# A change to a kernel

A Trainium2 kernel in Tile. Each change is traced through the code before it is run; then its result is given, and at the end why.

## The inputs

From the reference program:

~~~python
D_MODEL = 1024
BATCH = 1
SEQ = 1024
DEPTH = 1
MLA_HEADS = 8
MLA_Q_RANK = 384
MLA_KV_RANK = 256
MLA_NOPE = 64
MLA_ROPE = 32
MLA_V = 64
MLA_WIDTH = MLA_HEADS * MLA_V
ROPE_THETA = 10000.0
Q_BLOCK = 128
GLA_HEADS = 4
GLA_HEAD_K = 64
GLA_HEAD_V = 128
GLA_DK = GLA_HEADS * GLA_HEAD_K
GLA_DV = GLA_HEADS * GLA_HEAD_V
GLA_GATE_RANK = 16
GLA_GATE_NORMALIZER = 16.0
GLA_CHUNK = 64
PLE_DIM = 256
EPS = 1e-6
IN_SPLITS = (
    MLA_Q_RANK,
    MLA_KV_RANK,
    MLA_ROPE,
    MLA_WIDTH,
    GLA_DK,
    GLA_DK,
    GLA_DV,
    GLA_GATE_RANK,
    GLA_DV,
    D_MODEL,
    D_MODEL,
)
IN_WIDTH = sum(IN_SPLITS)
kernel_name = 'hybrid_mla_gla_gated_merge_ple'
_drawn_inputs = setup_inputs
def setup_inputs(seed: int = 0) -> dict:
    key = jax.random.key(seed)
    ks = jax.random.split(key, 24)
    f32 = jnp.float32
    def w(k, shape, fan_in):
        return jax.random.normal(k, shape, f32) * (fan_in ** -0.5)
    def gain(k, shape):
        return 1.0 + 0.02 * jax.random.normal(k, shape, f32)
    x = jax.random.normal(ks[0], (BATCH, SEQ, D_MODEL), f32)
    p = jax.random.normal(ks[1], (DEPTH, BATCH, SEQ, PLE_DIM), f32)
    offs = jax.random.randint(ks[2], (BATCH, 1), 0, 4096, dtype=jnp.int32)
    positions = offs + jnp.arange(SEQ, dtype=jnp.int32)[None, :]
    return {
        'x': x,
        'p': p,
        'positions': positions,
        'norm_in_g': gain(ks[3], (DEPTH, D_MODEL)),
        'w_in': w(ks[4], (DEPTH, D_MODEL, IN_WIDTH), D_MODEL),
        'q_norm_g': gain(ks[5], (DEPTH, MLA_Q_RANK)),
        'w_uq': w(ks[6], (DEPTH, MLA_Q_RANK, MLA_HEADS * (MLA_NOPE + MLA_ROPE)), MLA_Q_RANK),
        'kv_norm_g': gain(ks[7], (DEPTH, MLA_KV_RANK)),
        'w_ukv': w(ks[8], (DEPTH, MLA_KV_RANK, MLA_HEADS * (MLA_NOPE + MLA_V)), MLA_KV_RANK),
        'w_gk_up': w(ks[9], (DEPTH, GLA_GATE_RANK, GLA_DK), GLA_GATE_RANK),
        'b_gk': 0.1 * jax.random.normal(ks[10], (DEPTH, GLA_DK), f32),
        'gla_norm_g': gain(ks[11], (DEPTH, GLA_HEAD_V)),
        'w_mla_br': w(ks[12], (DEPTH, MLA_WIDTH, D_MODEL), MLA_WIDTH),
        'w_gla_br': w(ks[13], (DEPTH, GLA_DV, D_MODEL), GLA_DV),
        'w_out': w(ks[14], (DEPTH, D_MODEL, D_MODEL), D_MODEL),
        'w_ple': w(ks[15], (DEPTH, PLE_DIM, D_MODEL), PLE_DIM),
        'ple_norm_g': gain(ks[16], (DEPTH, D_MODEL)),
        'ple_gate_norm_g': gain(ks[17], (DEPTH, D_MODEL)),
        'w_ple_gate': w(ks[18], (DEPTH, D_MODEL, D_MODEL), D_MODEL),
        'final_norm_g': gain(ks[19], (D_MODEL,)),
    }
def setup_inputs(seed=0):
    import zlib
    import numpy as np
    out = dict(_drawn_inputs(seed))
    spreads = {}
    factors = {'norm_in_g': 4.885,
     'q_norm_g': 8.0,
     'kv_norm_g': 8.0,
     'b_gk': 4.464,
     'gla_norm_g': 29.001,
     'ple_norm_g': 50.168,
     'ple_gate_norm_g': 64.0,
     'final_norm_g': 8.024}
    for name, (base, spread) in spreads.items():
        noise = np.random.default_rng([zlib.crc32(name.encode()), seed]).standard_normal(out[name].shape)
        drawn = base * np.exp(spread * noise) if base else spread * noise
        out[name] = __import__('jax').numpy.asarray(drawn.astype(out[name].dtype))
    for name, factor in factors.items():
        out[name] = (out[name] * factor).astype(out[name].dtype)
    return out
~~~

## The kernel

This version passes the check below. Parts that the changes do not touch are left out, as marked.

~~~python
import math
import numpy as np
import concourse.bass as bass
import concourse.tile as tile
from concourse import mybir
F32 = mybir.dt.float32
F32R = mybir.dt.float32r
I32 = mybir.dt.int32
AF = mybir.ActivationFunctionType
ALU = mybir.AluOpType
PSUM = bass.MemoryType.PSUM
DRAM = bass.MemoryType.DRAM
P = 128
S = 1024
D = 1024
HALF = 512
# ... lines 17 to 24 stand in the diff
NVEC = 40
C_ID, C_GM, C_CM, C_RST, C_FREQ, C_SGN = 0, 128, 256, 1280, 1792, 1793
NCST = 1795
MAGIC = 12582912.0
TWO_PI = 2.0 * math.pi
def _pieces(v):
    a = np.float64(v)
    out = []
    for _ in range(2):
        m, e = math.frexp(a)
        p = math.ldexp(round(math.ldexp(m, 12)), e - 12)
        out.append(p)
        a = a - p
    out.append(float(np.float32(a)))
    return out
def hybrid_kernel(tc, a, out):
    nc = tc.nc
    from contextlib import ExitStack
    with ExitStack() as ctx:
        sp = ctx.enter_context(tc.tile_pool(name="slots", bufs=1))
        cp = ctx.enter_context(tc.tile_pool(name="cst", bufs=1))
        tp = ctx.enter_context(tc.tile_pool(name="tmp", bufs=NTMP))
        sm = ctx.enter_context(tc.tile_pool(name="small", bufs=4))
        dr = ctx.enter_context(tc.tile_pool(name="scratch", bufs=1, space=DRAM))
# ... lines 49 to 55 left out
        def alloc(dt=F32, name="t"):
            i = free.pop(0)
            t = pools[i >= NSLOT].tile([P, S], dt, tag=f"s{i}", name=uid(name))
            held[id(t)] = (i, t)
            return t
        def drop(*ts):
            for t in ts:
                if id(t) in held:
                    i, _ = held.pop(id(t))
                    free.append(i)
        def big(dt, name):
            return sp.tile([P, 8 * S], dt, tag="big", name=name)
        def t2(name, dt=F32):
            return tp.tile([P, HALF], dt, tag="t2", name=uid(name))
        def small(name, w, dt=F32, bufs=4):
            return sm.tile([P, w], dt, tag=f"{name}{w}", name=uid(name), bufs=bufs)
        def f(t):
            return t.bitcast(F32)
        def hs(h):
            return slice(h * HALF, (h + 1) * HALF)
        ident = cp.tile([P, P], F32, name="ident")
        ones = cp.tile([P, P], F32, name="ones")
        wm0 = cp.tile([P, NVEC + 128], F32, name="wm0")
# ... lines 79 to 86 left out
        def col(c):
            return vec[:, c : c + 1]
        def psum_pool(tags, ps):
            def get(tag, name="ps"):
                w, bufs = tags[tag]
                return ps.tile([P, w], F32, tag=tag, name=uid(name), bufs=bufs)
            return get
        def split(dst_hi, dst_lo, src, eng=None):
            nc.scalar.activation(dst_hi, src, AF.Copy)
            (eng or nc.vector).tensor_tensor(dst_lo, src, f(dst_hi), op=ALU.subtract)
        def split_gain(dst_hi, dst_lo, src, g):
            nc.scalar.activation(dst_hi, src, AF.Copy, scale=g)
            nc.vector.scalar_tensor_tensor(dst_lo, src, g, f(dst_hi), op0=ALU.mult, op1=ALU.subtract)
        def load_w(src, w, eng=None):
            raw = alloc(F32, "wr")
            nc.sync.dma_start(raw[:, :w], src)
            hi = alloc(F32R, "wh")
            lo = hi[:, HALF:S] if w <= HALF else alloc(F32R, "wl")
# ... lines 105 to 107 left out
        def mm3(ps, lh, ll, rh, rl, first, last, more=False):
            nc.tensor.matmul(ps, lh, rh, start=first, stop=False, skip_group_check=more)
            nc.tensor.matmul(ps, lh, rl, start=False, stop=False, skip_group_check=more)
            nc.tensor.matmul(ps, ll, rh, start=False, stop=last, skip_group_check=more)
        def halves(xh, xl):
            return lambda kt, h: (xh[kt][:, hs(h)], xl[kt][:, hs(h)])
        def pair(t):
            return t[:, 0:HALF], t[:, HALF:S]
        def bank(get, hi, lo, w, c0, kts, x, h, evict, tag="d"):
            ps = get(tag, "d")
            n = len(kts)
            for i, kt in enumerate(kts):
                c = slice(c0 + kt * w, c0 + kt * w + w)
                mm3(ps[:w], hi[:, c], lo[:, c], *x(kt, h), i == 0, i == n - 1)
            evict(h, ps)
        def stream(get, jobs, x, primed=None, ahead=1, order=None):
            order = order or [(n, h) for n in range(len(jobs)) for h in range(2)]
            ws, todo = {}, list(dict.fromkeys(n for n, _ in order))
            if primed:
                ws[todo.pop(0)] = primed
            def fetch():
                if todo:
                    n = todo.pop(0)
                    ws[n] = load_w(jobs[n][0], jobs[n][1] * jobs[n][2])
            while len(ws) < ahead:
                fetch()
            yield
            left = dict.fromkeys(range(len(jobs)), 2)
            for n, h in order:
                src, w, nk, evict = jobs[n]
                if left[n] == 2:
                    fetch()
                bank(get, *ws[n], w, 0, range(nk), x, h, evict)
                left[n] -= 1
# ... lines 142 to 158 stand in the diff
                    sums[n] = alloc(F32, "ws")
                s1, s2 = sums[n][:, :W], sums[n][:, W:]
                ws[n, j] = alloc(F32R, "sw")
                if j == 0:
                    nc.gpsimd.tensor_tensor(s1, a21, a22, op=ALU.add)
                    nc.gpsimd.tensor_tensor(s2, s1, a11, op=ALU.subtract)
                    nc.gpsimd.tensor_tensor(a21, a11, a21, op=ALU.subtract)
# ... lines 166 to 187 stand in the diff
                elif j == 1:
                    st["v"] = t2("v")
                    nc.vector.tensor_tensor(st["v"], st["b"], st["e"], op=ALU.add)
                elif j == 3:
                    w_, z = t2("w"), t2("z22")
                    st["u"] = w_
# ... lines 194 to 220 stand in the diff
            nc.vector.tensor_scalar(v, ss, 1.0 / n, EPS, op0=ALU.mult, op1=ALU.add)
            yi = small("ny", w, I32)
            nc.vector.tensor_scalar(yi, v.bitcast(I32), 1, None, op0=ALU.logical_shift_right)
            nc.vector.tensor_scalar(yi, yi, -1, 1597463007, op0=ALU.mult, op1=ALU.add)
            y = yi.bitcast(F32)
            for it in range(3):
# ... lines 227 to 230 left out
                nc.vector.scalar_tensor_tensor(o, t, 1.5, y, op0=ALU.add, op1=ALU.mult)
                y = o
        def newton1(dst, s1, s2, n):
            v = small("mv", 1)
            nc.vector.tensor_scalar(v, s1, s2, 0.5 / n, op0=ALU.add, op1=ALU.mult)
            yi = small("my", 1, I32)
            nc.vector.tensor_scalar(yi, v.bitcast(I32), 1, None, op0=ALU.logical_shift_right)
            nc.vector.tensor_scalar(yi, yi, -1, 1593268703 - 2**31, op0=ALU.mult, op1=ALU.add)
# ... lines 239 to 245 left out
        def rstd_rows(get, tag, acc, n, r):
            pr = get(tag, "ss")
# ... lines 248 to 250 left out
        def rstd_parts(r):
            rh, rl = small("rh", 8, F32R, bufs=2), small("rl", 8, bufs=2)
            nc.scalar.activation(rh, r, AF.Copy)
            nc.vector.tensor_tensor(rl, r, f(rh), op=ALU.subtract)
            return f(rh), rl
        def rstd_bcast(get, tag, parts, h):
            pb = get(tag, "rb")[:, :HALF]
            for i, r in enumerate(parts):
                dg = t2("dg", F32R)
                nc.vector.tensor_tensor(
                    dg.rearrange("p (t c) -> p t c", c=P),
                    ident.unsqueeze(1).to_broadcast([P, 4, P]),
# ... lines 263 to 267 left out
        d_e = [dr.tile([P, S], F32, name=f"d_e{m}") for m in range(8)]
        d_gm = [dr.tile([P, S], F32, name=f"d_gm{m}") for m in range(4)]
        d_ta = [dr.tile([P, S], F32, name=f"d_ta{m}") for m in range(8)]
# ... lines 271 to 276 stand in the diff
        def job(i, evict):
            return (a["w_in"][i * P : (i + 1) * P, :], P, 8, evict)
        rb = alloc(F32, "rb")
        kr = alloc(F32, "kr")
        gqkv = big(F32, "gqkv")
        gq = [gqkv[:, t * S : (t + 1) * S] for t in range(2)]
        gk = [gqkv[:, (2 + t) * S : (3 + t) * S] for t in range(2)]
# ... lines 284 to 290 stand in the diff
                def ev(h, ps):
                    nc.vector.scalar_tensor_tensor(gq[t][:, hs(h)], ps, 0.125, rb[:, hs(h)], op0=ALU.mult, op1=ALU.mult)
                return ev
            def ev_k(t):
# ... lines 295 to 302 stand in the diff
            nc.sync.dma_start(wm0, a["w_misc"][:, 0 : NVEC + 128])
            xq, xT = [[], []], []
# ... lines 305 to 351 stand in the diff
            gcst = alloc(F32, "gcst")
            nc.sync.dma_start(gcst[:, 0:HALF], a["cst"][:, C_RST : C_RST + HALF])
            nc.sync.dma_start(gcst[64:128, HALF : HALF + 256], a["w_gk_up"])
            rst = gcst[:, 0:HALF]
            wg = alloc(F32R, "wg")
            up, up_h, up_l, wgk = gcst[64:128, HALF : HALF + 256], wg[64:128, 0:256], wg[64:128, 256:512], wg[64:128, 512:768]
            split(up_h, up_l, up)
            for r, part in enumerate((up_h, up_l, up_h, up_l)):
                nc.sync.dma_start(f(wgk[16 * r : 16 * r + 16]), f(part[16 * r : 16 * r + 16]))
            gci = alloc(I32, "gci")
            nc.sync.dma_start(gci[:, :HALF], a["cmask"])
            gm16 = f(gci[:, HALF : HALF + P])
            nc.sync.dma_start(gm16, a["cst"][:, C_GM : C_GM + P])
            glow = alloc(F32R, "glow")
            nc.scalar.activation(glow[64:128], kr[64:128], AF.Copy)
            nc.vector.tensor_tensor(glow[96:128], kr[96:128], f(glow[96:128]), op=ALU.subtract)
            bt = [alloc(F32, f"b{t}") for t in range(2)]
            order = [(h, t) for h in range(2) for t in range(2)]
# ... lines 370 to 385 left out
            cs = [alloc(F32, "cs") for _ in range(2)]
            def rope_tables():
# ... lines 388 to 390 left out
                ang = alloc(F32, "ang")
# ... lines 392 to 394 left out
                kk = alloc(F32, "kk")
                for step in (2048.0, 1.0):
                    yield
                    nc.vector.tensor_scalar(kk, ang, 1.0 / (TWO_PI * step), MAGIC, op0=ALU.mult, op1=ALU.add)
                    nc.vector.tensor_scalar(kk, kk, MAGIC, None, op0=ALU.subtract)
                    for c in _pieces(TWO_PI * step):
                        yield
                        nc.vector.scalar_tensor_tensor(ang, kk, -c, ang, op0=ALU.mult, op1=ALU.add)
                pi_f = 3.1415925
                nc.vector.tensor_scalar(ang, ang, pi_f, -pi_f, op0=ALU.min, op1=ALU.max)
                nc.scalar.activation(cs[0], ang, AF.Sin, scale=0.5)
                nc.scalar.activation(cs[1], ang, AF.Sin, scale=fs[:, 1:2])
                nc.scalar.activation(kk[32:64], ang[32:64], AF.Sin, scale=fs[32:64, 2:3])
                nc.vector.tensor_tensor(cs[0], cs[0], cs[0], op=ALU.mult)
                yield
                nc.vector.tensor_scalar(cs[0], cs[0], -2.0, 1.0, op0=ALU.mult, op1=ALU.add)
                nc.vector.tensor_tensor(kr[0:32], kr[0:32], cs[0][0:32], op=ALU.mult)
                nc.vector.tensor_tensor(kk[0:32], kr[32:64], kk[32:64], op=ALU.mult)
                yield
                nc.vector.tensor_tensor(kr[0:32], kr[0:32], kk[0:32], op=ALU.add)
# ... lines 415 to 421 stand in the diff
            wv += [load_w(a["w_gv"][:, j * S : (j + 1) * S], S) for j in range(2, 4)]
            for tb in range(8):
                ps = get("d", "gv")
                for kt in range(8):
                    hi, lo = wv[kt // 2]
                    c = slice((kt % 2) * HALF, (kt % 2 + 1) * HALF)
                    xs = slice(tb % 4 * P, (tb % 4 + 1) * P)
                    xh_, xl_ = xin(kt, tb // 4)
                    mm3(ps, xh_[:, xs], xl_[:, xs], hi[:, c], lo[:, c], kt == 0, kt == 7)
                nc.scalar.activation(vtok(tb), ps, AF.Copy, scale=rx[:, tb : tb + 1])
                for _ in range(2):
                    next(rope, None)
            for hi, lo in wv:
                drop(hi, lo)
# ... lines 436 to 442 stand in the diff
                return gp.tile([P, P], F32, tag=f"st{t}", name=uid("st"), bufs=6)
            sg = [alloc(F32, f"sg{m}") for m in range(4)]
            getF = [get]
            def get_fill(*x):
                return getF[0](*x)
            def scaled(h, ps):
                z = t2("z")
                nc.vector.tensor_tensor(z, ps, rb[:, hs(h)], op=ALU.mult)
                return z
            def halved(h, ps):
                z = t2("z")
                nc.vector.scalar_tensor_tensor(z, ps, 0.5, rb[:, hs(h)], op0=ALU.mult, op1=ALU.mult)
                return z
            def ev_gg(m):
                def ev(h, ps):
                    z, th = halved(h, ps), t2("th")
                    nc.scalar.activation(th, z, AF.Tanh)
                    nc.vector.scalar_tensor_tensor(sg[m][:, hs(h)], th, 1.0, z, op0=ALU.add, op1=ALU.mult)
# ... lines 461 to 475 left out
            def ev_c(nm, n):
                lat[nm] = ([None] * n, [None])
                def of(j):
                    def ev(h, ps):
                        raw, acc_ = lat[nm]
# ... lines 481 to 500 left out
            def gla(t, h):
# ... lines 502 to 516 left out
                def rows(hd):
                    return slice(64 * hd, 64 * hd + 64)
                def cross(L, lt, rt):
                    for c in range(4):
                        for hd in range(2):
                            cs = slice(c * P, (c + 1) * P)
# ... lines 523 to 543 left out
                for c in range(4):
                    tb = 4 * h + c
                    for hd in range(2):
                        e0 = (2 * t + hd) * P
# ... lines 548 to 554 left out
                states = []
# ... lines 556 to 565 left out
                qe = g2("qe")
# ... lines 567 to 569 left out
                at = alloc(F32, "at")
                L = get("L", "L16")
# ... lines 572 to 604 left out
                for i, B in enumerate((8, 4, 2)):
                    r_ = level(B)
                    L = get("L", f"L{B}")
                    cross(L, r_, r_)
                    put(L, i)
                    yield
                dd, rq, rk = g2("dd"), g2("rq"), g2("rk")
                def v2(x):
                    return x.rearrange("p (n two) -> p n two", two=2)
# ... lines 614 to 621 left out
                nc.vector.tensor_tensor(v2(rk)[:, :, 1], v2(k)[:, :, 1], dd[:, 256:512], op=ALU.mult)
                L = get("L", "L1")
                cross(L, rk, rq)
                put(L, 3)
# ... lines 626 to 658 stand in the diff
                        nc.scalar.activation(junk[:, cs], os_[:, cs], AF.Square, accum_out=ss[:, hd * 4 + c : hd * 4 + c + 1])
                    oss.append(os_)
                drop(at)
                yield
# ... lines 663 to 665 left out
                for hd in range(2):
                    m = 2 * t + hd
                    os_ = oss[hd]
                    o4 = os_.rearrange("p (c n) -> p c n", c=4)
                    nc.gpsimd.tensor_tensor(o4, o4, rs[:, hd * 4 : hd * 4 + 4].unsqueeze(2).to_broadcast([P, 4, P]), op=ALU.mult)
                    pt = get("u", "oT")
# ... lines 672 to 678 stand in the diff
            jobs += [job(W_MA + m, ev_t(d_ta[m])) for m in range(5)]
            order = [(n, h) for n in range(12) for h in range(2)] + [(12, 1), (12, 0)]
            fill = stream(get_fill, jobs, xin, order=order)
            next(fill)
            def chain(t):
# ... lines 684 to 693 stand in the diff
        with tc.tile_pool(name="psS", bufs=1, space=PSUM) as psS:
            get = psum_pool({"d": (HALF, 4), "w": (HALF, 4)}, psS)
            getF[0] = get
            def tile_of(i, ev):
                return a["w_in"][i * P : (i + 1) * P, :], ev
            ts = [tile_of(W_MA + m, ev_t(d_ta[m])) for m in range(5, 8)]
            ts += [tile_of(W_MB, ev_t(d_tb[0]))]
            ts += [tile_of(W_CKV + j, ev_ckv(j)) for j in range(2)]
            ts += [tile_of(W_CQ + j, ev_cq(j)) for j in range(3)]
# ... lines 703 to 713 stand in the diff
                    nc.scalar.activation(r[n], r[n], AF.Copy, scale=col(V_IN + i + 4 * n))
                x11, x12, x21, x22 = (r[n][:, hs(h)] for n in range(2) for h in range(2))
                for q_ in tq:
                    q_.append(alloc(F32R, "tq"))
                nc.gpsimd.tensor_tensor(x11, x12, x11, op=ALU.subtract)
                nc.vector.tensor_tensor(x12, x22, x12, op=ALU.subtract)
                nc.gpsimd.tensor_tensor(x22, x22, x11, op=ALU.subtract)
                nc.vector.tensor_tensor(x21, x21, x22, op=ALU.subtract)
# ... lines 722 to 736 stand in the diff
                pass
            for q in range(7 * len(jobs)):
                next(pairs)
                j = q - 7 * (len(jobs) - 1)
                if j >= 0:
                    drop(*xs[j])
                if j == 3:
                    sg = [alloc(F32, f"sg{m}") for m in range(4)]
                    oh, ol = [], []
                    for m in range(4):
                        nc.sync.dma_start(sg[m], d_sg[m])
                        oh.append(alloc(F32R, "oh"))
                        ol.append(alloc(F32R, "ol"))
                        split(oh[m], ol[m], sg[m])
                        drop(sg[m])
            drop(rb)
            def finish_latent(get, t1_, t2_, nm, nfeat, gcol):
                raw, (acc_,) = lat[nm]
                n = len(raw)
# ... lines 756 to 760 left out
                for h in range(2):
                    pb = rstd_bcast(get, t2_, parts, h)
                    for j in range(n):
                        xs = raw[j][:, hs(h)]
                        nc.vector.scalar_tensor_tensor(xs, xs, col(gcol + j), pb, op0=ALU.mult, op1=ALU.mult)
                        split(ch[j][:, hs(h)], cl[j][:, hs(h)], xs)
                return ch, cl
            getB = []
            def ev_yb(m):
                def ev(h, ps):
                    tb_ = t2("tb")
                    nc.sync.dma_start(tb_, d_tb[m][:, hs(h)])
                    nc.vector.scalar_tensor_tensor(tb_, tb_, 1.0, ps, op0=ALU.add, op1=ALU.mult)
                    nc.sync.dma_start(d_zb[m][:, hs(h)], tb_)
                return ev
            yb = stream(lambda *x: getB[0](*x), [(a["w_gla_br"][m * P : (m + 1) * P, :], P, 4, ev_yb(m)) for m in range(8)], halves(oh, ol))
            kvh, kvl = finish_latent(get, "d", "d", "ckv", 256, V_KV)
            next(yb)
        with tc.tile_pool(name="psB", bufs=1, space=PSUM) as psB:
            get = psum_pool({"d": (HALF, 4), "S": (HALF, 3), "o": (HALF, 1)}, psB)
# ... lines 781 to 786 stand in the diff
            qh, ql = finish_latent(get, "o", "S", "cq", 384, V_Q)
            for _ in range(4):
                next(yb)
            qk = {}
            def rope_queries(g):
                hi, lo = load_w(a["w_qr"][g * P : (g + 1) * P, :], 384)
                def ev(h, ps):
                    t1, t_ = t2("rt"), t2("rt")
                    nc.vector.tensor_tensor(t1, ps, cs[0][:, hs(h)], op=ALU.mult)
                    nc.vector.tensor_tensor(t_[0:64], ps[64:128], cs[1][64:128, hs(h)], op=ALU.mult)
                    nc.vector.tensor_tensor(t_[64:128], ps[0:64], cs[1][0:64, hs(h)], op=ALU.mult)
                    nc.gpsimd.tensor_tensor(t1, t1, t_, op=ALU.add)
                    rh, rl = t2("rh", F32R), t2("rl", F32R)
                    split(rh, rl, t1)
                    for y, r_ in enumerate((rh, rl)):
                        nc.sync.dma_start(d_rq[g][y][:, hs(h)], f(r_))
                for h in range(2):
                    bank(get, hi, lo, P, 0, range(3), halves(qh, ql), h, ev)
                    yield
                drop(hi, lo)
            def make_pair(pr):
                hi, lo = load_w(a["w_qk"][pr * P : (pr + 1) * P, :], 640)
                yield
                for nm in ("qh", "ql", "kh", "kl"):
# ... lines 811 to 817 stand in the diff
                        nc.sync.dma_start(f(qk[nm, 2 * pr][64 + 16 * s_ : 80 + 16 * s_]), d_[s_])
                def ev(x):
                    def ev_(h, ps):
                        split(qk[x + "h", 2 * pr + 1][:, hs(h)], qk[x + "l", 2 * pr + 1][:, hs(h)], ps)
                    return ev_
                for x, c0, n, xh_, xl_ in (("q", 0, 3, qh, ql), ("k", 384, 2, kvh, kvl)):
                    for h in range(2):
                        bank(get, hi, lo, P, c0, range(n), halves(xh_, xl_), h, ev(x))
                        yield
                    for y in range(2):
                        nm = x + "hl"[y]
                        t0, t1 = f(qk[nm, 2 * pr]), f(qk[nm, 2 * pr + 1])
# ... lines 830 to 836 stand in the diff
                                    nc.sync.dma_start(t1[r + 16 * s_ : r + 16 * s_ + 16], d_[s_])
                drop(hi, lo)
            vp = big(F32R, "vp")
            for tb in range(8):
                ps = get("d", "v")
                hi, lo = wv_
                for kt in range(2):
                    c = slice(kt * HALF, (kt + 1) * HALF)
                    xs = slice(tb * P, (tb + 1) * P)
                    mm3(ps, kvh[kt][:, xs], kvl[kt][:, xs], hi[:, c], lo[:, c], kt == 0, kt == 1)
                v4 = vp[:, tb * S : (tb + 1) * S].rearrange("p (n two e) -> p n two e", two=2, e=64)
                split(v4[:, :, 0, :], v4[:, :, 1, :], ps.rearrange("p (n e) -> p n e", e=64))
            drop(*wv_)
            for _ in rope_queries(0):
                pass
            late_rope = rope_queries(1)
            first = make_pair(0)
            next(first)
            def scores(hn, hf, res):
# ... lines 856 to 863 left out
                for qb in range(4 * hf, 4 * hf + 4):
# ... lines 865 to 868 left out
                    nm = 3.0e38
                    for c0 in range(0, w, HALF):
                        c = slice(c0, min(w, c0 + HALF))
                        cw = c.stop - c0
                        st = get("S", "s")[:, :cw]
                        mm3(st, qh_[:, qs], ql_[:, qs], kh_[:, c], kl_[:, c], True, True)
                        low, nm = nm, small("nm", 1)
# ... lines 876 to 892 left out
            def weighted(hn, hf, pq, sl, rc4):
                pr, odd = divmod(hn, 2)
# ... lines 895 to 906 left out
                po = get("o", "o")
# ... lines 908 to 951 left out
            order = [(m, h) for h in range(2) for m in range(n_pre)] + [(m, h) for m in range(n_pre, 8) for h in range(2)]
            jobs = [(a["w_mla_br"][m * P : (m + 1) * P, :], P, 4, ev_ya(m)) for m in range(8)]
# ... lines 954 to 962 left out
            def embed():
# ... lines 964 to 972 left out
                for tb in range(8):
                    xs = slice(tb * P, (tb + 1) * P)
# ... lines 975 to 1000 left out
            prev = None
            for n in range(16):
                hn, hf = divmod(n, 2)
                if n % 4 == 2 and n < 14:
                    mk = make_pair(n // 4 + 1)
                    next(mk)
                pq = []
                wt = weighted(*prev) if prev is not None else iter(())
                per = 2 if hf == 0 else 1
                for i, _ in enumerate(scores(hn, hf, pq)):
                    if (n, i) in ((2, 1), (4, 3)):
                        next(late_rope)
                        if n == 4:
                            for _ in late_rope:
                                pass
                            drop(*cs)
                    for _ in range(per):
                        next(wt, None)
                    if next(mk, 0) == 0:
                        pump()
                for _ in wt:
                    pass
                if hf:
                    drop(*(qk[x, hn] for x in ("qh", "ql", "kh", "kl")))
# ... lines 1025 to 1031 stand in the diff
                    next(emb, None)
                if n > 12:
                    for h in range(2):
                        parts(n - 13, h)
                prev = (hn, hf, *pq)
            getC.append(get)
            parts(3, 0)
            next(ya)
            for n, _ in enumerate(weighted(*prev)):
                next(emb, None)
                if n >= 9 - n_pre:
                    next(ya)
            for _ in emb:
                pass
            parts(3, 1)
            drop(cmask)
        with tc.tile_pool(name="psC", bufs=1, space=PSUM) as psC:
            get = psum_pool({"d": (HALF, 5), "t": (HALF, 3)}, psC)
            getC.append(get)
# ... lines 1051 to 1057 left out
            def ev_x2(m):
                def ev(h, ps):
# ... lines 1060 to 1062 left out
                    xs = t2("xr")
# ... lines 1064 to 1068 left out
            def turn():
                m, h, xs = late.pop(0)
# ... lines 1071 to 1079 left out
            jobs = [(a["w_out"][m * P : (m + 1) * P, :], P, 8, ev_x2(m)) for m in range(8)]
# ... lines 1081 to 1089 left out
            r2 = []
# ... lines 1091 to 1102 left out
            def block(tb, b, c0, w, et):
# ... lines 1104 to 1106 left out
                for kt in range(8):
                    hi, lo = wpg[b][kt // per]
                    c = slice((kt % per) * bw + c0, (kt % per) * bw + c0 + w)
                    xs = slice(tb * P, (tb + 1) * P)
# ... lines 1111 to 1114 left out
                xq = x2m[:, tb, o : o + w]
# ... lines 1116 to 1130 left out
            for tb in range(8):
# ... lines 1132 to 1138 left out
                c0 = cut % HALF
# ... lines 1140 to 1154 left out
def _constants():
# ... lines 1156 to 1165 left out
    rows = np.arange(P)
# ... lines 1167 to 1174 left out
def _layout(inputs):
# ... lines 1176 to 1183 left out
    cq, ckv, kr, gm, gq, gk, gv, gl, gg, ma, mb = seg
    krs = np.concatenate([kr[16:], kr[:16]])
    w_misc = _tiles(w, np.concatenate([kr, krs, gl, gl, gl, gl]))
# ... lines 1187 to 1190 left out
    for pr in range(4):
        A, B = 2 * pr, 2 * pr + 1
        n = np.concatenate([np.arange(h * 96, h * 96 + 64) for h in (A, B)])
        kn = np.concatenate([np.arange(h * 128, h * 128 + 64) for h in (A, B)])
        parts.append(np.concatenate([_tiles(wq, n), _tiles(wkv, kn)], axis=1))
    o["w_qk"] = np.ascontiguousarray(np.concatenate(parts, axis=0))
    rows = [np.arange(h * 96 + 64 + s, h * 96 + 80 + s) for g4 in (0, 4) for s in (0, 16) for h in range(g4, g4 + 4)]
# ... lines 1198 to 1228 left out
~~~

## The check

Each version is built for the chip and then run in the instruction-level simulator with its race detector on. The run must end, and the outputs must be finite and agree with the reference within bounds. A version can fail by a data race, a semaphore race, a deadlock, NaN or inf, wrong values, a read of memory that it has not written, or a refusal by the build. The simulator fills memory that was never written with NaN and refuses most reads of bytes that still belong to an earlier tile. Tile gives a tile its slot at its first write; tiles of one tag take their slots in the order in which the code first writes them, while other ready work may be reordered; a deadlock over slots is found when the kernel is built.

## Change 1, to the kernel above

~~~diff
--- before.py
+++ after.py
@@ -17,8 +17,8 @@
 EPS = 1e-6
 HEADS = 8
 SCALE = (64 + 32) ** -0.5
-NSLOT = 35
-NMORE = 6
+NSLOT = 37
+NMORE = 2
 NTMP = 8
 NG = 9
 V_IN, V_Q, V_KV, V_BGK, V_GLA, V_PLE, V_PG, V_FIN = 0, 8, 11, 13, 15, 16, 24, 32
@@ -142,17 +142,20 @@
                 if not left[n]:
                     drop(*ws.pop(n))
                 yield
-        def strassen(get, jobs, xs, ahead=4, done=None):
+        def strassen(get, jobs, xs, ahead=4):
             raws, sums, ws, st = {}, {}, {}, {}
             W = HALF
+            order = [(0, j) for j in (0, 4, 6, 1, 2, 3, 5)]
+            order += [(n, j) for n in range(1, len(jobs)) for j in range(7)]
             def load(n):
                 if n < len(jobs):
                     raws[n] = [alloc(F32, "wr") for _ in range(2)]
                     for r, src in zip(raws[n], jobs[n][0]):
                         nc.sync.dma_start(r, src)
-            def prep(n, j):
-                if n >= len(jobs):
+            def prep(q):
+                if q >= len(order):
                     return
+                n, j = order[q]
                 r1, r2 = raws[n]
                 a11, a12, a21, a22 = r1[:, :W], r1[:, W:], r2[:, :W], r2[:, W:]
                 if j == 0:
@@ -166,22 +169,24 @@
                 if j == 6:
                     nc.gpsimd.tensor_tensor(a12, a12, s2, op=ALU.subtract)
                 split(*pair(ws[n, j]), (a11, s2, s1, a21, a12, a22, a12)[j])
-                if j == 5:
-                    drop(r2)
+                if q % 7 == 5:
+                    drop(raws[n][n > 0])
                     load(n + 1)
-                if j == 6:
-                    drop(raws.pop(n)[0], sums.pop(n))
+                if q % 7 == 6:
+                    drop(*raws.pop(n), sums.pop(n))
             def run(n, j):
-                b = "abcbadc"[j]
+                b = ("abcbadc" if n else "abcbydx")[j]
                 first = b not in st
                 if first:
                     st[b] = get("w", "w" + b)
                 hi, lo = pair(ws[n, j])
                 for i in range(4):
                     c = slice(i * P, (i + 1) * P)
-                    mm3(st[b], hi[:, c], lo[:, c], *pair(xs[j][i]), first and i == 0, i == 3, b != "d")
+                    mm3(st[b], hi[:, c], lo[:, c], *pair(xs[j][i]), first and i == 0, i == 3, b in "abc")
                 drop(ws.pop((n, j)))
                 _, ev1, ev2 = jobs[n]
+                def plus(t, b):
+                    nc.vector.tensor_tensor(t, st[b], t, op=ALU.add)
                 if j == 0:
                     st["e"] = t2("e")
                     nc.scalar.activation(st["e"], st["a"], AF.Copy)
@@ -194,27 +199,33 @@
                     nc.vector.tensor_tensor(w_, st["b"], st["e"], op=ALU.add)
                     nc.vector.tensor_tensor(z, st["c"], w_, op=ALU.add)
                     ev2(1, z)
+                    if not n:
+                        plus(st["v"], "c")
+                        plus(st["v"], "x")
+                        ev1(1, st["v"])
                 elif j == 4:
-                    ev1(0, st["a"])
+                    if n:
+                        ev1(0, st["a"])
+                    else:
+                        z = t2("z11")
+                        nc.vector.tensor_tensor(z, st["y"], st["e"], op=ALU.add)
+                        ev1(0, z)
                 elif j == 5:
-                    z = st["u"]
-                    nc.vector.tensor_tensor(z, st["d"], z, op=ALU.add)
-                    ev2(0, z)
-                elif j == 6:
-                    z = st["v"]
-                    nc.vector.tensor_tensor(z, st["c"], z, op=ALU.add)
-                    ev1(1, z)
+                    plus(st["u"], "d")
+                    ev2(0, st["u"])
+                elif j == 6 and n:
+                    plus(st["v"], "c")
+                    ev1(1, st["v"])
+                if j == order[7 * n + 6][1]:
                     st.clear()
             load(0)
             yield
             for q in range(ahead):
-                prep(*divmod(q, 7))
+                prep(q)
             yield
-            for q in range(7 * len(jobs)):
-                prep(*divmod(q + ahead, 7))
-                run(*divmod(q, 7))
-                if done:
-                    done(*divmod(q, 7))
+            for q, (n, j) in enumerate(order):
+                prep(q + ahead)
+                run(n, j)
                 yield
         def newton(dst, ss, n, w):
             v = small("nv", w)
@@ -271,6 +282,8 @@
         d_tb = [dr.tile([P, S], F32, name=f"d_tb{m}") for m in range(8)]
         d_rc = [dr.tile([1, HALF], F32, name=f"d_rc{n}") for n in range(16)]
         d_rq = [[dr.tile([P, S], F32, name=f"d_rq{g}{y}") for y in range(2)] for g in range(2)]
+        d_krt = dr.tile([P, S], F32, name="d_krt")
+        d_cs = [dr.tile([P, S], F32, name=f"d_cs{y}") for y in range(2)]
         d_sg = [dr.tile([P, S], F32, name=f"d_sg{m}") for m in range(4)]
         d_zb = [dr.tile([P, S], F32, name=f"d_zb{m}") for m in range(8)]
         W_GQ, W_GK, W_GG, W_GM, W_MA, W_CQ, W_CKV, W_MB = 0, 2, 4, 8, 12, 20, 23, 25
@@ -284,7 +297,7 @@
         def vtok(tb):
             return gqkv[:, 4 * S + tb * HALF : 4 * S + (tb + 1) * HALF]
         with tc.tile_pool(name="ps0", bufs=1, space=PSUM) as ps0:
-            get = psum_pool({"d": (HALF, 6), "u": (HALF, 2)}, ps0)
+            get = psum_pool({"d": (HALF, 7), "u": (HALF, 1)}, ps0)
             def ev_misc(h, ps):
                 nc.vector.tensor_tensor(kr[:, hs(h)], ps, rb[:, hs(h)], op=ALU.mult)
             def ev_q(t):
@@ -295,8 +308,6 @@
                 def ev(h, ps):
                     nc.vector.tensor_tensor(gk[t][:, hs(h)], ps, rb[:, hs(h)], op=ALU.mult)
                 return ev
-            jobs = [job(W_GQ + t, ev_q(t)) for t in range(2)]
-            jobs += [job(W_GK + t, ev_k(t)) for t in range(2)]
             pw = get("u", "warm")
             for _ in range(4):
                 nc.tensor.matmul(pw.rearrange("p (t c) -> p t c", c=P), ones_r, ones_r.unsqueeze(1).to_broadcast([P, 4, P]), start=True, stop=True)
@@ -305,47 +316,69 @@
             acc = [alloc(F32, "xacc"), alloc(F32, "xacc")]
             def xin(kt, h):
                 return pair(xq[h][kt])
-            first = stream(get, jobs, xin)
-            for k in range(8):
-                t = alloc(F32, "xT")
-                if k == 0:
-                    wr = alloc(F32, "wr")
-                    w0 = alloc(F32R, "wh"), alloc(F32R, "wl")
-                    for h in range(2):
-                        nc.sync.dma_start(t[:, hs(h)], a["xT"][0:P, hs(h)])
-                    nc.sync.dma_start(wr[:, 128:1024], a["w_misc"][:, NVEC + 128 : NVEC + 1024])
-                    split(w0[0][:, 0:128], w0[1][:, 0:128], wm0[:, NVEC : NVEC + 128])
+            w3 = [(alloc(F32, "wr"), alloc(F32R, "wh"), alloc(F32R, "wl")) for _ in range(3)]
+            src3 = [a["w_misc"][:, NVEC : NVEC + S]] + [job(W_GQ + t, None)[0] for t in range(2)]
+            ev3 = [ev_misc, ev_q(0), ev_q(1)]
+            ps3 = [[None, None] for _ in range(3)]
+            def load3(n, c0, c1):
+                raw, hi, lo = w3[n]
+                c = slice(c0, c1)
+                if n == 0 and c0 == 0:
+                    split(hi[:, c], lo[:, c], wm0[:, NVEC : NVEC + c1])
                 else:
-                    nc.sync.dma_start(t, a["xT"][k * P : (k + 1) * P, :])
-                for h in range(2):
-                    xq[h].append(alloc(F32R, f"x{h}{k}"))
-                    split_gain(*xin(k, h), t[:, hs(h)], col(V_IN + k))
-                if k == 0:
-                    split(w0[0][:, 128:1024], w0[1][:, 128:1024], wr[:, 128:1024])
-                    drop(wr)
-                xT.append(t)
-                if k == 1:
-                    next(first)
-                if k == 1:
-                    nc.sync.dma_start(ident, a["cst"][:, C_ID : C_ID + P])
-            for k in range(8):
+                    nc.sync.dma_start(raw[:, c], src3[n][:, c])
+                    split(hi[:, c], lo[:, c], raw[:, c])
+                if c1 == S:
+                    drop(raw)
+            def square(k):
                 if k < 2:
                     nc.scalar.activation(acc[k], xT[k], AF.Square)
                 else:
                     nc.scalar.activation(xT[k], xT[k], AF.Square)
                     eng = nc.gpsimd if k % 2 == 0 else nc.vector
                     eng.tensor_tensor(acc[k % 2], acc[k % 2], xT[k], op=ALU.add)
+                drop(xT[k])
+            for k in range(8):
+                t = alloc(F32, "xT")
+                for c in (hs(0), hs(1)) if k == 0 else (slice(0, S),):
+                    nc.sync.dma_start(t[:, c], a["xT"][k * P : (k + 1) * P, c])
+                if k == 0:
+                    load3(0, 0, P)
+                for h in range(2):
+                    xq[h].append(alloc(F32R, f"x{h}{k}"))
+                    split_gain(*xin(k, h), t[:, hs(h)], col(V_IN + k))
+                xT.append(t)
+                if k == 0:
+                    load3(0, P, S)
+                    load3(1, 0, 256)
+                    load3(2, 0, 256)
+                if 0 < k < 3:
+                    load3(k, 256, S)
+                if k == 2:
+                    nc.sync.dma_start(ident, a["cst"][:, C_ID : C_ID + P])
+                for n in range(3):
+                    _, hi, lo = w3[n]
+                    for h in range(2):
+                        if k == 0:
+                            ps3[n][h] = get("d", "d")
+                        c = slice(k * P, (k + 1) * P)
+                        mm3(ps3[n][h], hi[:, c], lo[:, c], *xin(k, h), k == 0, k == 7)
+                if k:
+                    square(k - 1)
+            square(7)
+            first = stream(get, [job(W_GK + t, ev_k(t)) for t in range(2)], xin)
+            next(first)
             nc.vector.tensor_tensor(acc[0], acc[0], acc[1], op=ALU.add)
-            drop(*xT)
             rstd_rows(get, "u", acc[0], D, rx)
             drop(*acc)
             parts = rstd_parts(rx)
             for h in range(2):
                 pb = rstd_bcast(get, "u", parts, h)
                 nc.scalar.activation(rb[:, hs(h)], pb, AF.Copy)
-            for h in range(2):
-                bank(get, *w0, P, 0, range(8), xin, h, ev_misc)
-            drop(*w0)
+            for n in range(3):
+                for h in range(2):
+                    ev3[n](h, ps3[n][h])
+                drop(*w3[n][1:])
             for _ in first:
                 pass
             wv = [load_w(a["w_gv"][:, j * S : (j + 1) * S], S) for j in range(2)]
@@ -415,7 +448,10 @@
                 split(krt[0:32], krt[32:64], kr[0:32])
                 nc.scalar.activation(krt[64:96], f(krt[0:32]), AF.Copy, scale=0.5)
                 nc.scalar.activation(krt[96:128], f(krt[32:64]), AF.Copy, scale=0.5)
-                drop(ang, kk, kr)
+                nc.sync.dma_start(d_krt, f(krt))
+                for y in range(2):
+                    nc.sync.dma_start(d_cs[y], cs[y])
+                drop(ang, kk, kr, krt, *cs)
                 yield
             krt = alloc(F32R, "krt")
             rope = rope_tables()
@@ -436,7 +472,7 @@
         with tc.tile_pool(name="psG", bufs=1, space=PSUM) as psG:
             gctx = ExitStack()
             gp = gctx.enter_context(tc.tile_pool(name="gtmp", bufs=NG))
-            get = psum_pool({"d": (HALF, 2), "L": (S, 2), "o": (HALF, 1), "u": (HALF, 1)}, psG)
+            get = psum_pool({"d": (HALF, 3), "L": (S, 2), "u": (HALF, 1)}, psG)
             def g2(name, dt=F32):
                 return gp.tile([P, HALF], dt, tag="g2", name=uid(name))
             def state_tile(t):
@@ -626,33 +662,31 @@
                 yield
                 ss = small("gss", 8)
                 oss = []
-                prev = None
+                po = [get("L", "o") for _ in range(2)]
+                prev = {}
+                for c in range(4):
+                    tb = 4 * h + c
+                    cs = slice(c * P, (c + 1) * P)
+                    st = states[c]
+                    for part in range(2 if st is None else 3):
+                        for hd in range(2):
+                            k2 = hd ^ (part == 1)
+                            r, hc = rows(k2), slice(hd * HALF + c * P, hd * HALF + (c + 1) * P)
+                            e0 = (2 * t + hd) * P
+                            lt, rt = (at[r, hc], vtok(tb)[r, e0 : e0 + P]) if part < 2 else (qe[r, cs], st[r, :])
+                            i1 = nc.tensor.matmul(po[k2][:, hc], lt, rt, start=part < 2, stop=part == 2 or st is None or k2 != hd)
+                            if (k2, hd) in prev:
+                                tc.add_manual_dep(
+                                    i1.ins,
+                                    prev[k2, hd].ins.name,
+                                    mybir.DependencyInfo(mybir.DependencyClass.NoSync, mybir.DependencyReason.DATA),
+                                    reason="one group at a time in a bank",
+                                )
+                            prev[k2, hd] = i1
                 for hd in range(2):
-                    po = get("o", "o")
-                    e0 = (2 * t + hd) * P
-                    for c in range(4):
-                        tb = 4 * h + c
-                        cs = slice(c * P, (c + 1) * P)
-                        st = states[c]
-                        i1 = nc.tensor.matmul(
-                            po[:, cs],
-                            at[:, hd * HALF + c * P : hd * HALF + (c + 1) * P],
-                            vtok(tb)[:, e0 : e0 + P],
-                            start=True,
-                            stop=st is None,
-                        )
-                        if c:
-                            tc.add_manual_dep(
-                                i1.ins,
-                                prev.ins.name,
-                                mybir.DependencyInfo(mybir.DependencyClass.NoSync, mybir.DependencyReason.DATA),
-                                reason="one group at a time in a bank",
-                            )
-                        prev = i1
-                        if st is not None:
-                            prev = nc.tensor.matmul(po[:, cs], qe[rows(hd), cs], st[rows(hd), :], start=False, stop=True)
                     os_ = g2("os")
-                    nc.scalar.activation(os_, po, AF.Copy)
+                    nc.scalar.activation(os_, po[0][:, hs(hd)], AF.Copy)
+                    nc.vector.tensor_tensor(os_, po[1][:, hs(hd)], os_, op=ALU.add)
                     junk = t2("junk")
                     for c in range(4):
                         cs = slice(c * P, (c + 1) * P)
@@ -672,7 +706,6 @@
                     for c in range(4):
                         nc.tensor.transpose(pt[:, c * P : (c + 1) * P], os_[:, c * P : (c + 1) * P], ident)
                     nc.vector.scalar_tensor_tensor(sg[m][:, hs(h)], pt, col(V_GLA), sg[m][:, hs(h)], op0=ALU.mult, op1=ALU.mult)
-                    nc.sync.dma_start(d_sg[m][:, hs(h)], sg[m][:, hs(h)])
                 yield
             jobs = [job(W_GG + m, ev_gg(m)) for m in range(4)]
             jobs += [job(W_GM + m, ev_gm(m)) for m in range(4)]
@@ -684,10 +717,29 @@
                 for h in range(2):
                     yield from gla(t, h)
             next(fill)
-            for n, _ in enumerate(zip(chain(0), chain(1))):
-                if n not in (5, 16):
+            def load_x(i):
+                raw[i] = [alloc(F32, "xr") for _ in range(2)]
+                for n in range(2):
+                    nc.sync.dma_start(raw[i][n], a["xT"][(i + 4 * n) * P : (i + 4 * n + 1) * P, :])
+            def keep(t):
+                for m in (2 * t, 2 * t + 1):
+                    nc.sync.dma_start(d_sg[m], sg[m])
+                    drop(sg[m])
+                drop(bt[t])
+            raw = {}
+            one, two, lag = chain(0), chain(1), 7
+            for n in range(22 + lag):
+                if n < 22:
+                    next(one)
+                if n >= lag:
+                    next(two)
+                if n not in (8, 10, 12, 14, 17, 20, 23):
                     next(fill)
-            drop(*bt, gci, *sg)
+                if n == 22:
+                    keep(0)
+                    load_x(0)
+                    load_x(1)
+            drop(gci)
             gctx.close()
             pools[1] = ctx.enter_context(tc.tile_pool(name="slots2", bufs=1))
             free.extend(range(NSLOT, NSLOT + NMORE))
@@ -703,11 +755,6 @@
             ts += [tile_of(W_MB + m, ev_t(d_tb[m])) for m in range(1, 8)]
             jobs = [((p_[0], q_[0]), p_[1], q_[1]) for p_, q_ in zip(ts[::2], ts[1::2])]
             tq = [[], [], [], []]
-            raw = {}
-            def load_x(i):
-                raw[i] = [alloc(F32, "xr") for _ in range(2)]
-                for n in range(2):
-                    nc.sync.dma_start(raw[i][n], a["xT"][(i + 4 * n) * P : (i + 4 * n + 1) * P, :])
             def operand_sums(i):
                 r = raw.pop(i)
                 for n in range(2):
@@ -722,15 +769,19 @@
                 for q_, x in zip(tq, (x11, x22, x12, x21)):
                     split(*pair(q_[i]), x)
                 drop(*r)
-            for i in range(4):
-                load_x(i)
+            load_x(2)
+            load_x(3)
+            keep(1)
             xs = [xq[0][:4], tq[1], tq[0], tq[2], xq[0][4:], tq[3], xq[1][4:]]
             pairs = strassen(get, jobs, xs)
-            for i in range(4):
-                next(fill)
-                operand_sums(i)
+            next(fill)
+            operand_sums(0)
+            operand_sums(1)
+            next(fill)
+            operand_sums(2)
+            next(fill)
             next(pairs)
-            next(fill)
+            operand_sums(3)
             drop(*xq[1][:4])
             next(pairs)
             for _ in fill:
@@ -781,6 +832,9 @@
             getB.append(get)
             cmask = alloc(F32, "cm")
             nc.sync.dma_start(cmask, a["cst"][:, C_CM : C_CM + S])
+            cs = [alloc(F32, "cs") for _ in range(2)]
+            for y in range(2):
+                nc.sync.dma_start(cs[y], d_cs[y])
             wv_ = load_w(a["w_v"], S)
             for _ in range(2):
                 next(yb)
@@ -811,7 +865,7 @@
                     for hn in (2 * pr, 2 * pr + 1):
                         qk[nm, hn] = alloc(F32R, nm)
                 for y, nm in enumerate(("kh", "kl")):
-                    nc.sync.dma_start(f(qk[nm, 2 * pr][64:96]), f(krt[32 * y : 32 * y + 32]))
+                    nc.sync.dma_start(f(qk[nm, 2 * pr][64:96]), d_krt[32 * y : 32 * y + 32])
                 for y, nm in enumerate(("qh", "ql")):
                     d_ = d_rq[pr // 2][y].rearrange("(s h r) c -> h s r c", s=2, h=4)[2 * pr % 4]
                     for s_ in range(2):
@@ -830,7 +884,7 @@
                         nc.sync.dma_start(t0[0:64], t1[0:64])
                         for r in (0, 32):
                             if x == "k":
-                                nc.sync.dma_start(t1[r : r + 32], f(krt[64 + 32 * y : 96 + 32 * y]))
+                                nc.sync.dma_start(t1[r : r + 32], d_krt[64 + 32 * y : 96 + 32 * y])
                             else:
                                 d_ = d_rq[pr // 2][y].rearrange("(s h r) c -> h s r c", s=2, h=4)[2 * pr % 4 + 1]
                                 for s_ in range(2):
@@ -1025,7 +1079,7 @@
                     for _ in mk if hn % 2 else ():
                         pass
                 if n == 11:
-                    drop(*qh, *ql, *kvh, *kvl, krt)
+                    drop(*qh, *ql, *kvh, *kvl)
                     side.append(emb)
                     next(emb)
                 if n == 15:
~~~

### Trace

1. Hunks in order.
- `NSLOT` 35→37, `NMORE` 6→2.
- `strassen`: per-job `order`, new drops, six PSUM names for job 0.
- DRAM tiles `d_krt`, `d_cs`.
- ps0 tags: d 7, u 1. The first three weight tiles run k-outer in six banks.
- `rope_tables` stores and drops `krt`, `cs`.
- psG tags: d 3, L 2 (two banks each), u 1.
- `gla` output: `po` is two L tiles, split by row half.
- Chains lag by 7; `keep`, `load_x` move.
- psS prologue reorders. psB reloads `cs`; `make_pair` reads `d_krt`.

2. SBUF in gtmp's lifetime, bytes per partition: slots 37·4096 = 151552, big 32768, tmp 8·2048 = 16384, g2 9·2048 = 18432, states 2·6·512 = 6144. Sum 225280. `ident`, `ones` and `wm0` add 512+512+672, giving 226976. The Trainium skill gives 224 KiB active, 229376, so 2400 remain for `small` and the omitted lines 79 to 86. Its 208 KiB after descriptor scratch is already exceeded by the earlier code (35 slots make 217088), so that reserve is not what this build enforces. The `small` tags are mostly 8 or 1 words times 4 buffers, around a hundred bytes each. The remainder cannot be formed; a tight margin stays open.

3. ps0 banks: 7+1 = 8. `ps3` takes six d tiles at k=0, `u` is reused serially. Does any weight column get read before its write? k=0 needs columns 0:128: n=0 from `wm0`, n=1,2 from `load3(n, 0, 256)`. k=1 needs 128:256, covered. k=2 needs 256:384: `load3(1,256,S)` came at k=1, `load3(2,256,S)` at k=2 before the matmul. k=7 is covered by the same. Each bank has one group, start at k=0, stop at k=7, so no start clears another's bits.

4. Slots in ps0 at k=7: rb, kr, acc 2, hi/lo 6, xq 16, xT 2 = 28. `stream` adds at most 5. Under 37. `square(k-1)` drops each xT after its split and square are written in code; Tile's release carries the wait. `ev3` runs after `rb` is written, and `first` after that.

5. `krt` and `cs`. All four 32-row groups of `krt` are written before `nc.sync.dma_start(d_krt, f(krt))`; `cs` is full-height. The drops free slot numbers only; the next writer waits on the store's release. `make_pair` reads `d_krt[32*y...]` and `d_krt[64+32*y...]`, the same rows as before, as F32. `rope_queries` reads the rebound `cs` after its reload from `d_cs`; `gla`'s own `cs` is local. DRAM tiles are tracked by Tile. Closed.

6. psG banks: 3 + 2·2 + 1 = 8. In the new `gla` loop, take hd=0: part 0 writes `po[0][:,0:128]` from rows 0:64, part 1 writes `po[1]` from rows 64:128, part 2 accumulates in `po[0]` with `qe`, `st` rows 0:64. For hd=1, part 0 writes `po[1]` columns 512 on, from rows 64:128; part 1 writes `po[0]` from rows 0:64; part 2 accumulates in `po[1]`. So `po[k2]` is always written by row tile k2. The Trainium skill forbids different row tiles in one bank × quadrant at once; none meet here.

7. Does a start clear an open group? Bank (k2=hd, hd) sees part 0 start, part 2 stop, then the next chunk's start; `prev[k2, hd]` chains them on the tensor queue. Bank (k2≠hd, hd) sees one-matmul groups. With `st` None, part 0 stops itself. The two partial sums are joined by `activation` from `po[0]` and a vector add with one PSUM input. The contraction over 128 rows is complete.

8. Can two L tiles at once stall the other chain? The section from `po` to the evacuation has no yield, so both are read in contiguous code. Printed `cross`/`put` pairs also finish an L before yielding; L16's handling is in lines 572 to 604, left out. Likewise the count of live g2 tiles under lag 7 cannot be formed. Even an L held over would be read by instructions that need no part of `po` as printed. No cycle is shown.

9. Fill count: 12·2+2 = 26 items. Old: 1 + 20 + 5 = 26, which fixes 22 chain steps. New: 29 trips less 7 skips = 22, plus 1 before and 3 after = 26. Chain one finishes at n=21, `keep(0)` at 22; chain two runs n=7..28, `keep(1)` later, before `sg` is rebound. By n=10, ten fill items are done, so `sg` (items 0..7) is written before its first gated multiply.

10. psS slots: rb+xq 17, raws 8, fill 4 = 29 after `keep(1)`. `operand_sums(0)` and `(1)` peak at 35, leaving 33; a fill drop gives 31; `(2)` peaks at 35, leaving 33; `load(0)` makes 35; `(3)` peaks at 39, exactly 37+2, leaving 37. Dropping four xq gives 33; prep of four adds 5. Steady Strassen: 29 + ws 5 + raws 3 + sum 1 = 38. It fits.

11. Strassen job 0, order 0,4,6,1,2,3,5. j=4 splits a12 before j=6 overwrites it; s2 exists from j=0. At q=5 (j=3) r1 is dropped, its a11 and a12 done; j=5 uses r2. Later jobs drop r2 at j=5 and keep r1 for j=6. A second drop is skipped by `held`.

12. Values for job 0: y+e = M4+M0; v = M1+M0, then +c +x = M0+M1+M2+M6; u = M0+M1+M3, then +M5; z22 = u+M2. These match the old accumulations. Six w names share four buffers: a, y, x, b; c follows a after `e` is copied; d follows y after z11. x and c wait for j=3, already fed. `st.clear()` falls on j=5 for job 0, j=6 afterwards. The e, v, u, z tiles stay under eight.

13. psB and psC slot totals depend on omitted allocations: 39 replaces 41 while `krt` saves one. Step 10 shows 39 to be the exact need of psS; the later totals stay unseen.

14. No printed line yields a fault. The riskiest new access is the split `po` accumulation, closed by one row tile per tile and the `prev[k2, hd]` edge. The remaining risk is space or slots refused by the build, then a slot deadlock among L or g2. The forecast is a pass.

Verdict before the run: it passes the check (chance of passing: 73 in 100).

### Result

The version passed the check.

## Why change 1 passed

A near version read memory that it had not written, or went out of bounds:

~~~text
RuntimeError: Attempt to read data for sbuf tensor wh_13_163 (id: 25) accessed memory that's uninitialized
~~~

From that version to this one:

~~~diff
--- before.py
+++ after.py
@@ -18,6 +18,6 @@
 HEADS = 8
 SCALE = (64 + 32) ** -0.5
-NSLOT = 34
-NMORE = 5
+NSLOT = 37
+NMORE = 2
 NTMP = 8
 NG = 9
@@ -214,5 +214,5 @@
                     plus(st["u"], "d")
                     ev2(0, st["u"])
-                elif n:
+                elif j == 6 and n:
                     plus(st["v"], "c")
                     ev1(1, st["v"])
@@ -351,6 +351,6 @@
                 if k == 0:
                     load3(0, P, S)
-                if k < 2:
-                    load3(k + 1, 0, 256)
+                    load3(1, 0, 256)
+                    load3(2, 0, 256)
                 if 0 < k < 3:
                     load3(k, 256, S)
~~~

The change's first matmuls need weights that are still arriving. At `k == 0` the loop `for n in range(3)` already calls `mm3` with `hi[:, c]` for columns 0:128 of all three weight tiles.

In this version `load3(0, 0, P)`, `load3(1, 0, 256)` and `load3(2, 0, 256)` all stand before that loop. At `k == 1` columns 128:256 are covered for every tile. `load3(2, 256, S)` comes at `k == 2`, ahead of the read of 256:384. Code order makes each write a producer that Tile orders before the read.

The near version had `if k < 2: load3(k + 1, 0, 256)`. At `k == 0` that fills tile 1 only; tile 2 is first written at `k == 1`, after its columns 0:128 were read. The message, uninitialized data in sbuf tensor `wh_13_163`, fits: "wh" is the name of the high part in `w3`. `load_w` uses that name too, but it is the same in both versions, and in the near lines only the tile of `n == 2` is read before its first write.

The rule, that a read of memory never written can fail a version, as these matmuls' read did in the near version, comes from the check and the message.

The other risky place, two `po` tiles, holds: `po[k2]` is written only from rows 64·k2 to 64·k2+63, so different row tiles never share a bank, which the Trainium skill forbids at once. `prev[k2, hd]` keeps one accumulation group at a time in a bank. The pass shows this for the simulator; the chip was not run.

The trace in hindsight. Step 3 decided it, testing the very columns that failed in the near version.

Step 9, "which fixes 22 chain steps": a drain loop ends `fill`, so that sum only caps them at 22; `if n < 22` gives the count.

Step 10, "exactly 37+2": 23 items are done by then, so the first later `next(fill)` finishes job 11 (27 slots) and the third finishes job 12. Peaks on its own base are 31, 33, 35 and 37; after the `xq` drop 31, after four preps 36. Its steady 38 stands.

Step 13, "39 to be the exact need of psS": that count reaches 38.

Steps 2, 8, 10 and 13 rested on left-out lines, the latent tiles among them. The pass settles space and slot deadlock for this build.

To carry over. When a load loop is merged with a k-outer matmul loop over several weight tiles, list for the first trips which columns of each tile are read and find the earlier line that writes them.
